# A change to a kernel

A Trainium2 kernel in Tile for eight cores. Each change is traced through the code before it is run; then its result is given, and at the end why.

## The inputs

From the reference program:

~~~python
D_MODEL = 1024
BATCH = 1
SEQ = 256
DEPTH = 1
GMLP_WIDTH = D_MODEL
GMLP_GROUPS = 4
GMLP_CHUNK = 128
N_HEADS = 8
HEAD_DIM = D_MODEL // N_HEADS
ATTN_WIDTH = N_HEADS * HEAD_DIM
MOBA_BLOCK = 256
MOBA_TOPK = 3
MOBA_QCHUNK = 16
N_EXPERTS = 32
TOP_K = 4
D_EXPERT = D_MODEL
SWIGLU_LIMIT = 7.0
SWIGLU_ALPHA = 1.702
MOE_BLOCK = 256
LN_EPS = 1e-5
DEEPNORM_ALPHA = (2 * DEPTH) ** 0.25
DEEPNORM_BETA = (8 * DEPTH) ** -0.25
IN_SPLITS = (GMLP_WIDTH, GMLP_WIDTH, ATTN_WIDTH, ATTN_WIDTH, ATTN_WIDTH, D_MODEL, D_MODEL)
IN_COLS = sum(IN_SPLITS)
kernel_name = "hybrid_gmlp_moba_moe_deepnorm"
_drawn_inputs = setup_float32
def setup_float32(seed: int = 0) -> dict:
    key = jax.random.key(0)
    ks = jax.random.split(key, 24)
    f32 = jnp.float32
    def nrm(k, shape, scale):
        return jax.random.normal(k, shape, f32) * scale
    D, L, E, F = D_MODEL, DEPTH, N_EXPERTS, D_EXPERT
    C, G = GMLP_CHUNK, GMLP_GROUPS
    return {
        "x": nrm(ks[0], (BATCH, SEQ, D), 1.0),
        "ln_in_g": 1.0 + nrm(ks[1], (D,), 0.02),
        "ln_in_b": nrm(ks[2], (D,), 0.02),
        "w_in": nrm(ks[3], (L, D, IN_COLS), D ** -0.5),
        "gmlp_ln_g": 1.0 + nrm(ks[4], (L, GMLP_WIDTH), 0.02),
        "gmlp_ln_b": nrm(ks[5], (L, GMLP_WIDTH), 0.02),
        "w_spatial": nrm(ks[6], (L, G, C, C), C ** -0.5),
        "b_spatial": 1.0 + nrm(ks[7], (L, G, C), 0.02),
        "w_branch_a": nrm(ks[8], (L, GMLP_WIDTH, D), GMLP_WIDTH ** -0.5),
        "w_branch_b": nrm(ks[9], (L, ATTN_WIDTH, D), ATTN_WIDTH ** -0.5),
        "w_out": nrm(ks[10], (L, D, D), DEEPNORM_BETA * D ** -0.5),
        "ln_mix_g": 1.0 + nrm(ks[11], (L, D), 0.02),
        "ln_mix_b": nrm(ks[12], (L, D), 0.02),
        "w_router": nrm(ks[13], (L, D, E), D ** -0.5),
        "b_router": nrm(ks[14], (L, E), 0.01),
        "w_up": nrm(ks[15], (L, E, D, 2 * F), D ** -0.5),
        "b_up": nrm(ks[16], (L, E, 2 * F), 0.01),
        "w_down": nrm(ks[17], (L, E, F, D), DEEPNORM_BETA * F ** -0.5),
        "b_down": nrm(ks[18], (L, E, D), 0.01),
        "ln_ffn_g": 1.0 + nrm(ks[19], (L, D), 0.02),
        "ln_ffn_b": nrm(ks[20], (L, D), 0.02),
    }
def setup_float32(seed=0):
    import zlib
    import numpy as np
    out = dict(_drawn_inputs(seed))
    spreads = {}
    factors = {'gmlp_ln_g': 74.075,
     'gmlp_ln_b': 79.767,
     'b_spatial': 58.538,
     'b_router': 3.477,
     'b_up': 8.0,
     'b_down': 8.0,
     'ln_ffn_g': 23.04,
     'ln_ffn_b': 23.807}
    for name, (base, spread) in spreads.items():
        noise = np.random.default_rng([zlib.crc32(name.encode()), seed]).standard_normal(out[name].shape)
        drawn = base * np.exp(spread * noise) if base else spread * noise
        out[name] = __import__('jax').numpy.asarray(drawn.astype(out[name].dtype))
    for name, factor in factors.items():
        out[name] = (out[name] * factor).astype(out[name].dtype)
    return out
def setup_inputs():
    return {k: jnp.asarray(v).astype(jnp.bfloat16) for k, v in setup_float32(0).items()}
~~~

## The kernel

This version passes the check below.

~~~python
from concourse import mybir
import concourse.bass as bass
C8 = ("core_a", "core_b", "hbm")
C4 = ("core_a", "core_b")
GROUPS = [list(range(8))]
BF = mybir.dt.bfloat16
FH = mybir.dt.float16
F32 = mybir.dt.float32
I32 = mybir.dt.int32
ALU = mybir.AluOpType
ACTF = mybir.ActivationFunctionType
ET = mybir.EngineType
AX = mybir.AxisListType
EPS = 1e-5
ALPHA = 2.0 ** 0.25
YS = 1.0 / 64.0
DEPTH = 4
NWARM = 13
def input_shard_spec():
    return {
        "gmlp_ln_g": (None, C8),
        "gmlp_ln_b": (None, C8),
        "w_spatial": (None, C4, None, None),
        "b_spatial": (None, C4, None),
        "w_branch_a": (None, None, C8),
        "w_branch_b": (None, None, C8),
        "w_out": (None, C8, None),
        "w_up": (None, C8, None, None),
        "b_up": (None, C8, None),
        "w_down": (None, C8, None, None),
        "b_down": (None, C8, None),
    }
def kernel(tc, ins, outs):
    nc = tc.nc
    v, s, g, pe, sy = nc.vector, nc.scalar, nc.gpsimd, nc.tensor, nc.sync
    with (
        tc.sbuf_pool(name="wts", bufs=1) as wp,
        tc.sbuf_pool(name="keep", bufs=1) as kp,
        tc.sbuf_pool(name="work", bufs=2) as rp,
        tc.psum_pool(name="ps", bufs=1) as pp,
    ):
        _body(tc, nc, v, s, g, pe, sy, wp, kp, rp, pp, ins, outs)
def _body(tc, nc, v, s, g, pe, sy, wp, kp, rp, pp, ins, outs):
    KB = 1024
    def PA():
        return pp.tile([128, 512], F32, name="pa", tag="A", bufs=4)
    def PB(dt=F32):
        return pp.tile([128, 2048 // mybir.dt.size(dt)], dt, name="pb", tag="B", bufs=4)
    def K(shape, dt, name):
        return kp.tile(shape, dt, name=name)
    def nbytes(shape, dt):
        n = mybir.dt.size(dt)
        for d in shape[1:]:
            n *= d
        return (n + 31) // 32 * 32
    off = [144 * KB]
    off2 = [144 * KB]
    def EA(shape, dt, name):
        off[0] -= nbytes(shape, dt)
        assert off[0] >= 96 * KB, off[0]
        return wp.tile(shape, dt, name=name, offset=off[0])
    def EB(shape, dt, name):
        off2[0] -= nbytes(shape, dt)
        assert off2[0] >= 124 * KB, off2[0]
        return wp.tile(shape, dt, name=name, offset=off2[0])
    pid = nc.partition_id(engines=[ET.SP, ET.Pool])
    xt = [EA([128, 1024], BF, f"x{t}") for t in range(2)]
    xh = [EA([128, 1024], FH, f"xh{t}") for t in range(2)]
    x = ins["x"][0]
    for t in range(2):
        sy.dma_start(out=xt[t][:], in_=x[t * 128:(t + 1) * 128, :])
    rows = EA([81, 128], BF, "rows")
    NT = 7
    win = [EA([128, 8, 128], BF, f"win{i}") for i in range(NT)]
    wb = EA([128, 8, 128], BF, "wb")
    xo = EA([128, 256], BF, "xo")
    def xo_load(t):
        sy.dma_start(
            out=xo[t * 64:(t + 1) * 64, :],
            in_=x[bass.ds(pid * 16 + t * 128, 16), :].rearrange("p (q c) -> q p c", q=4),
        )
    s.dma_start(out=rows[0:8, :], in_=ins["ln_in_g"][:].rearrange("(k c) -> k c", c=128))
    s.dma_start(out=rows[8:16, :], in_=ins["ln_in_b"][:].rearrange("(k c) -> k c", c=128))
    s.dma_start(out=rows[16:80, :], in_=ins["b_up"][0].rearrange("e (j c) -> (e j) c", c=128))
    s.dma_start(out=rows[80:81, :], in_=ins["gmlp_ln_g"][:, :])
    wsp = EA([128, 128], BF, "wsp")
    crow = EA([1, 256], BF, "crow")
    grow = EA([4, 6, 256], BF, "grow")
    wr = EA([128, 8, 32], BF, "wr")
    br = EA([1, 32], BF, "br")
    bd = K([4, 1024], BF, "bd")
    wa = EA([128, 8, 128], BF, "wa")
    wo = EA([128, 1024], BF, "wo")
    s.dma_start(out=wb[:], in_=ins["w_branch_b"][0].rearrange("(p k) c -> p k c", k=8))
    s.dma_start(out=wr[:], in_=ins["w_router"][0].rearrange("(k p) e -> p k e", p=128))
    def grow_load(en, i):
        k = ("ln_in_g", "ln_in_b", "ln_mix_g", "ln_mix_b", "ln_ffn_g", "ln_ffn_b")[i]
        a = ins[k][:] if len(ins[k].shape) == 1 else ins[k][0]
        en.dma_start(out=grow[:, i, :], in_=a.rearrange("(q c) -> q c", q=4))
    wv = ins["w_in"][0].rearrange("(k p) (s c) -> p k s c", p=128, s=NT)
    for n, i in enumerate((1, 0, 2, 3, 4, 5, 6)):
        sy.dma_start(out=win[i][:], in_=wv[:, :, i, bass.ds(pid * 128, 128)])
        if n == 1:
            sy.dma_start(out=wsp[:], in_=ins["w_spatial"][0, 0])
        if n in (1, 2):
            xo_load(n - 1)
        if n in (4, 5):
            grow_load(sy, n)
    sy.dma_start(out=wa[:], in_=ins["w_branch_a"][0].rearrange("(p k) c -> p k c", k=8))
    sy.dma_start(out=wo[:], in_=ins["w_out"][0])
    ident = K([128, 128], FH, "ident")
    v.memset(ident[:], 0.0)
    g.affine_select(out=ident[:], in_=ident[:], compare_op=ALU.not_equal, fill=1.0, base=0, pattern=[[-1, 128]], channel_multiplier=1)
    identb = K([128, 128], BF, "identb")
    v.tensor_copy(out=identb[:], in_=ident[:])
    mhalf = K([128, 2], F32, "mhalf")
    v.memset(mhalf[:], -0.5)
    junk = K([128, 1], F32, "junk")
    v.memset(junk[:], 0.0)
    s.activation(out=junk[:], in_=junk[:], func=ACTF.Gelu)
    mneg = K([128, 128], BF, "mneg")
    v.memset(mneg[:], 0.0)
    g.affine_select(out=mneg[:], in_=mneg[:], compare_op=ALU.is_ge, fill=1e30, base=0, pattern=[[-1, 128]], channel_multiplier=1)
    g.dma_start(out=crow[0:1, 0:128], in_=ins["gmlp_ln_b"][:, :])
    g.dma_start(out=crow[0:1, 128:256], in_=ins["b_spatial"][0])
    for i in range(4):
        grow_load(g, i)
    g.dma_start(out=br[:], in_=ins["b_router"][:, :])
    g.dma_start(out=bd[:], in_=ins["b_down"][0])
    wz = wp.tile([128, 512], BF, name="wz", offset=0)
    v.memset(wz[:], 0.0)
    pw = PA()
    for _ in range(NWARM):
        pe.matmul(pw[:], lhsT=wz[:, 0:128], rhs=wz[:], start=True, stop=True)
    stream = []
    Wg, Wu, Wd = {}, {}, {}
    def pace():
        n = len(stream)
        if n > DEPTH:
            tc.add_manual_dep(
                stream[-1].ins,
                stream[n - 1 - DEPTH].ins.name,
                mybir.DependencyInfo(mybir.DependencyClass.Sync, mybir.DependencyReason.DATA),
                reason="pace",
            )
    def load_expert(e):
        base = (e % 3) * 48 * KB
        up = ins["w_up"][0, e].rearrange("(k p) (h c n) -> p k h c n", p=128, h=2, c=4)
        fine = e < 2
        for c in range(4):
            for h, W in ((0, Wg), (1, Wu)):
                t = wp.tile([128, 8, 256], BF, name=f"w{h}{e}_{c}", offset=base + (2 * c + h) * 4 * KB)
                W[e, c] = t
                for k in ((0, 4), (4, 8)) if fine else ((0, 8),):
                    stream.append(sy.dma_start(out=t[:, k[0]:k[1], :], in_=up[:, k[0]:k[1], h, c, :]))
                    pace()
        if e == 3:
            for hh in range(2):
                for i in range(2):
                    t = wp.tile([128, 4, 512], BF, name=f"wd{e}_{hh}{i}", offset=base + (32 + (2 * hh + i) * 4) * KB)
                    src = ins["w_down"][0, e, i * 512:(i + 1) * 512, hh * 512:(hh + 1) * 512].rearrange("(j p) n -> p j n", p=128)
                    for j in range(4):
                        Wd[e, 4 * i + j, hh] = t[:, j, :]
                    for j in ((0, 2), (2, 4)) if hh and i else ((0, 4),):
                        stream.append(sy.dma_start(out=t[:, j[0]:j[1], :], in_=src[:, j[0]:j[1], :]))
                        pace()
            return
        for i in range(4):
            t = wp.tile([128, 2, 1024], BF, name=f"wd{e}_{i}", offset=base + (32 + i * 4) * KB)
            for j in range(2):
                for hh in range(2):
                    Wd[e, 2 * i + j, hh] = t[:, j, hh * 512:(hh + 1) * 512]
            for j in ((0, 1), (1, 2)) if fine else ((0, 2),):
                stream.append(
                    sy.dma_start(
                        out=t[:, j[0]:j[1], :],
                        in_=ins["w_down"][0, e, i * 256 + j[0] * 128:i * 256 + j[1] * 128, :].rearrange("(j p) n -> p j n", p=128),
                    )
                )
                pace()
    st_m = K([128, 2, 2], F32, "st_m")
    st_r = K([128, 8, 4], F32, "st_r")
    ya_m = K([128, 256], FH, "ya_m")
    yb_m = K([128, 256], FH, "yb_m")
    ya_r = EA([128, 8, 256], FH, "ya_r")
    yb_r = EA([128, 8, 256], FH, "yb_r")
    p_m = EB([128, 2, 1024], FH, "p_m")
    p_r = K([128, 2, 1024], FH, "p_r")
    h_m = K([128, 256], BF, "h_m")
    h_r = K([128, 2, 1024], BF, "h_r")
    G_m = K([32, 32], F32, "G_m")
    G_r = K([128, 2, 4], F32, "G_r")
    f_r = p_r
    o_m = K([128, 256], BF, "o_m")
    o_r = h_r
    shared = [st_r, ya_r, yb_r, p_r, h_r, G_r]
    with tc.collective(replica_groups=GROUPS, shared_outs=[t[:] for t in shared], sems=14) as cc:
        sems = list(cc.sems)
        def xchg(dst, src, i, src_ap=None, **kw):
            inc = cc.remote_dma_broadcast_einops(
                dst[:], src[:] if src_ap is None else src_ap, remote_sem=sems[i], **kw)
            cc.wait_inc(sems[i], inc, acquire=[dst[:]])
        cols = K([128, 81], F32, "cols")
        ptr = PB(BF)
        pe.transpose(ptr[:, 0:81], rows[:], identb[0:81, 0:81])
        v.tensor_copy(out=cols[:], in_=ptr[:, 0:81])
        for _ in range(4):
            pe.matmul(pw[:], lhsT=wz[:, 0:128], rhs=wz[:], start=True, stop=True)
        hT = EA([128, 8, 2, 128], FH, "hT")
        for t in range(2):
            bs = rp.tile([128, 2, 6], F32, name="bs")
            for i in range(2):
                v.bn_stats(out=bs[:, i, :], in_=xt[t][:, i * 512:(i + 1) * 512])
            mv = rp.tile([128, 2], F32, name="mv")
            v.bn_aggr(out=mv[:], in_=bs[:])
            rs = rp.tile([128, 1], F32, name="rs")
            v.tensor_scalar(out=rs[:], in0=mv[:, 1:2], scalar1=EPS, scalar2=None, op0=ALU.add)
            g.tensor_tensor(out=rs[:], in0=rs[:], in1=mhalf[:, 0:1], op=ALU.pow)
            v.tensor_scalar(out=xh[t][:], in0=xt[t][:], scalar1=mv[:, 0:1], scalar2=rs[:], op0=ALU.subtract, op1=ALU.mult)
        pk = [PB(FH) for _ in range(2)]
        for t in range(2):
            for k in range(8):
                o = pk[k // 4][:].rearrange("p (k t n) -> p k t n", k=4, t=2)[:, k % 4, t, :]
                pe.transpose(o, xh[t][:, k * 128:(k + 1) * 128], ident[:])
        for k in range(8):
            o = hT[:, k].rearrange("p t n -> p (t n)")
            i = pk[k // 4][:].rearrange("p (k n) -> p k n", k=4)[:, k % 4, :]
            if k < 4:
                v.tensor_scalar(out=o, in0=i, scalar1=cols[:, k:k + 1], scalar2=cols[:, 8 + k:9 + k], op0=ALU.mult, op1=ALU.add)
            else:
                s.activation(out=o, in_=i, func=ACTF.Identity, bias=cols[:, 8 + k:9 + k], scale=cols[:, k:k + 1])
        def projT(i):
            p = PA()
            for k in range(8):
                pe.matmul(p[:, 0:256], lhsT=win[i][:, k, :], rhs=hT[:, k].rearrange("p t n -> p (t n)"), start=(k == 0), stop=(k == 7))
            return p
        def projN(i):
            p = PA()
            for t in range(2):
                for k in range(8):
                    pe.matmul(p[:, t * 128:(t + 1) * 128], lhsT=hT[:, k, t, :], rhs=win[i][:, k, :], start=(k == 0), stop=(k == 7))
            return p
        va = EA([128, 2, 128], F32, "va")
        p = projN(1)
        s.activation(out=va[:].rearrange("p t c -> p (t c)"), in_=p[:, 0:256], func=ACTF.Gelu)
        for t in range(2):
            bs = rp.tile([128, 6], F32, name="bs1")
            v.bn_stats(out=bs[:], in_=va[:, t, :])
            v.bn_aggr(out=st_m[:, t, :], in_=bs[:])
            v.scalar_tensor_tensor(out=st_m[:, t, 1:2], in0=st_m[:, t, 0:1], scalar=st_m[:, t, 0:1], in1=st_m[:, t, 1:2], op0=ALU.mult, op1=ALU.add)
        v.tensor_scalar(out=st_m[:, :, 1:2], in0=st_m[:, :, 1:2], scalar1=EPS, scalar2=None, op0=ALU.add)
        xchg(st_r, st_m, 0, src_ap=st_m[:].rearrange("p t m -> p (t m)"), repeat="R p f -> S p R f")
        uT = K([128, 256], F32, "uT")
        p = projT(0)
        s.activation(out=uT[:], in_=p[:, 0:256], func=ACTF.Gelu)
        qT = EA([128, 256], FH, "qT")
        p = projT(2)
        v.tensor_scalar(out=qT[:], in0=p[:, 0:256], scalar1=-(128.0 ** -0.5), scalar2=None, op0=ALU.mult)
        kT = EA([128, 256], FH, "kT")
        p = projT(3)
        s.copy(out=kT[:], in_=p[:, 0:256])
        vt = EA([128, 2, 128], FH, "vt")
        p = projN(4)
        v.tensor_copy(out=vt[:].rearrange("p t c -> p (t c)"), in_=p[:, 0:256])
        sc = []
        for t in range(2):
            p = PB()
            pe.matmul(p[:, 0:128 * (t + 1)], lhsT=qT[:, t * 128:(t + 1) * 128], rhs=kT[:, 0:128 * (t + 1)], start=True, stop=False)
            pe.matmul(p[:, t * 128:t * 128 + 128], lhsT=identb[:], rhs=mneg[:], start=False, stop=True)
            sc.append(p)
        ex = EB([128, 2, 256], FH, "ex")
        D = EB([128, 2, 128], FH, "D")
        for t in range(2):
            n = 128 * (t + 1)
            mn = rp.tile([128, 1], F32, name="mn")
            v.tensor_reduce(out=mn[:], in_=sc[t][:, 0:n], axis=AX.X, op=ALU.min)
            sm = rp.tile([128, 1], F32, name="sm")
            s.activation(out=ex[:, t, 0:n], in_=sc[t][:, 0:n], func=ACTF.Exp, bias=mn[:], scale=-1.0, accum_out=sm[:])
            v.reciprocal(out=sm[:], in_=sm[:])
            v.tensor_scalar(out=D[:, t, :], in0=ident[:], scalar1=sm[:], scalar2=None, op0=ALU.mult)
        PT0 = EB([128, 256], FH, "PT0")
        PT1 = EB([128, 128], FH, "PT1")
        p = PB()
        pe.matmul(p[:, 0:128], lhsT=ex[:, 0, 0:128], rhs=D[:, 0, :], start=True, stop=True)
        pe.matmul(p[:, 128:256], lhsT=ex[:, 1, 0:128], rhs=D[:, 1, :], start=True, stop=True)
        pe.matmul(p[:, 256:384], lhsT=ex[:, 1, 128:256], rhs=D[:, 1, :], start=True, stop=True)
        v.tensor_copy(out=PT0[:], in_=p[:, 0:256])
        v.tensor_copy(out=PT1[:], in_=p[:, 256:384])
        p = PB()
        pe.matmul(p[:, 0:256], lhsT=vt[:, 0, :], rhs=PT0[:], start=True, stop=False)
        pe.matmul(p[:, 128:256], lhsT=vt[:, 1, :], rhs=PT1[:], start=False, stop=True)
        v.tensor_copy(out=yb_m[:], in_=p[:, 0:256])
        xchg(yb_r, yb_m, 2, repeat="R (c k) f -> S (R c) k f", sizes={"k": 8})
        gts = []
        for i, scl in ((5, 0.5), (6, 0.5 * YS)):
            p = projT(i)
            th = EB([128, 256], F32, f"th{i}")
            s.activation(out=th[:], in_=p[:, 0:256], func=ACTF.Tanh, scale=0.5)
            v.tensor_scalar(out=th[:], in0=th[:], scalar1=1.0, scalar2=scl, op0=ALU.add, op1=ALU.mult)
            gts.append(th)
        g.affine_select(out=wsp[:], in_=wsp[:], compare_op=ALU.is_ge, fill=0.0, base=0, pattern=[[-1, 128]], channel_multiplier=1)
        p = PB(BF)
        pe.transpose(p[:, 0:128], wsp[:], identb[:])
        wT = EB([128, 128], BF, "wT")
        v.tensor_copy(out=wT[:], in_=p[:, 0:128])
        onec = K([128, 1], BF, "onec")
        v.memset(onec[:], 1.0)
        p = PB()
        pe.matmul(p[0:1, 0:128], lhsT=onec[:], rhs=wT[:], start=True, stop=True)
        rsum = K([1, 128], F32, "rsum")
        s.copy(out=rsum[:], in_=p[0:1, 0:128])
        crf = K([1, 256], F32, "crf")
        v.tensor_copy(out=crf[:], in_=crow[:])
        onef = K([1, 128], F32, "onef")
        v.memset(onef[:], 1.0)
        p = PB()
        pe.matmul(p[:, 0:128], lhsT=crf[0:1, 0:128], rhs=rsum[:], start=True, stop=False)
        pe.matmul(p[:, 0:128], lhsT=onef[:], rhs=crf[0:1, 128:256], start=False, stop=True)
        Rb = EB([128, 2, 128], F32, "Rb")
        for t in range(2):
            s.copy(out=Rb[:, t, :], in_=p[:, 0:128])
        mall = K([128, 2, 2], F32, "mall")
        v.tensor_reduce(out=mall[:].rearrange("p t m -> p (t m)"), in_=st_r[:].rearrange("p r f -> p f r"), axis=AX.X, op=ALU.add)
        v.tensor_scalar(out=mall[:], in0=mall[:], scalar1=0.125, scalar2=None, op0=ALU.mult)
        v2 = K([128, 2], F32, "v2")
        v.tensor_tensor(out=v2[:], in0=mall[:, :, 0], in1=mall[:, :, 0], op=ALU.mult)
        v.tensor_tensor(out=v2[:], in0=v2[:], in1=mall[:, :, 1], op=ALU.subtract)
        v.tensor_scalar(out=v2[:], in0=v2[:], scalar1=-1.0, scalar2=EPS, op0=ALU.mult, op1=ALU.max)
        g.tensor_tensor(out=v2[:], in0=v2[:], in1=mhalf[:], op=ALU.pow)
        vn = EB([128, 2, 128], FH, "vn")
        p = PB()
        for t in range(2):
            v.tensor_scalar(out=vn[:, t, :], in0=va[:, t, :], scalar1=mall[:, t, 0:1], scalar2=v2[:, t:t + 1], op0=ALU.subtract, op1=ALU.mult)
            pe.matmul(p[:, t * 128:(t + 1) * 128], lhsT=vn[:, t, :], rhs=wT[:], start=True, stop=True)
        vs = EB([128, 256], F32, "vs")
        v.scalar_tensor_tensor(out=vs[:], in0=p[:, 0:256], scalar=cols[:, 80:81], in1=Rb[:].rearrange("p t c -> p (t c)"), op0=ALU.mult, op1=ALU.add)
        v.scalar_tensor_tensor(out=ya_m[:], in0=vs[:], scalar=YS, in1=uT[:], op0=ALU.mult, op1=ALU.mult)
        xchg(ya_r, ya_m, 1, repeat="R (c k) f -> S (R c) k f", sizes={"k": 8})
        identf = K([128, 128], F32, "identf")
        v.tensor_copy(out=identf[:], in_=ident[:])
        b0 = K([128, 32], FH, "b0")
        b1 = K([128, 32], FH, "b1")
        v.memset(b0[:], 0.0)
        v.memset(b1[:], 0.0)
        b0f = K([128, 16], F32, "b0f")
        v.tensor_reduce(out=b0f[:], in_=identf[:].rearrange("p (r q) -> p q r", r=8), axis=AX.X, op=ALU.add)
        v.tensor_copy(out=b0[:, 0:16], in_=b0f[:])
        v.tensor_copy(out=b1[:, 16:32], in_=b0[:, 0:16])
        bq = K([128, 2, 4, 16], F32, "bq")
        for t in range(2):
            v.tensor_reduce(
                out=bq[:, t, 0, :], in_=identf[:, t * 64:(t + 1) * 64].rearrange("k (q p) -> k p q", q=4),
                axis=AX.X, op=ALU.add)
        v.tensor_scalar(out=bq[:, :, 0, :], in0=bq[:, :, 0, :], scalar1=0.25, scalar2=None, op0=ALU.mult)
        for q in range(1, 4):
            v.tensor_copy(out=bq[:, :, q, :], in_=bq[:, :, 0, :])
        bsel = K([4, 128], BF, "bsel")
        v.memset(bsel[:], 1.0)
        bs4 = bsel[:].rearrange("k (t q p) -> k t q p", t=2, q=4)
        g.affine_select(out=bs4, in_=bs4, compare_op=ALU.is_equal, fill=0.0, base=0, pattern=[[0, 2], [1, 4], [0, 16]], channel_multiplier=-1)
        epsr = K([1, 2], F32, "epsr")
        v.memset(epsr[:, 0:1], 0.0)
        v.memset(epsr[:, 1:2], EPS)
        gains = K([128, 6, 256], BF, "gains")
        for i in range(3):
            p = PB()
            pe.matmul(p[:], lhsT=bsel[:], rhs=grow[:, 2 * i:2 * i + 2, :].rearrange("q i c -> q (i c)"), start=True, stop=True)
            s.copy(out=gains[:, 2 * i:2 * i + 2, :].rearrange("q i c -> q (i c)"), in_=p[:])
        bqs = K([128, 128], F32, "bqs")
        v.tensor_scalar(out=bqs[:], in0=bq[:].rearrange("k t q p -> k (t q p)"), scalar1=1.0 / 256.0, scalar2=None, op0=ALU.mult)
        def ln_own(src, sq, gi, out, square=True):
            if square:
                xs = rp.tile([128, 256], FH, name="xs", bufs=1)
                v.scalar_tensor_tensor(out=xs[:], in0=src, scalar=1.0, in1=src, op0=ALU.mult, op1=ALU.mult, accum_out=sq[:, 1:2])
            p = PB()
            pe.matmul(p[:, 0:2], lhsT=onef[:], rhs=epsr[:], start=True, stop=False)
            pe.matmul(p[:, 0:2], lhsT=bqs[:], rhs=sq[:], start=False, stop=True)
            m2 = rp.tile([128, 1], F32, name="m2")
            v.tensor_scalar(out=m2[:], in0=p[:, 0:1], scalar1=p[:, 0:1], scalar2=-1.0, op0=ALU.mult, op1=ALU.mult)
            rs = rp.tile([128, 1], F32, name="rso")
            v.tensor_scalar(out=rs[:], in0=m2[:], scalar1=p[:, 1:2], scalar2=EPS, op0=ALU.add, op1=ALU.max)
            g.tensor_tensor(out=rs[:], in0=rs[:], in1=mhalf[:, 0:1], op=ALU.pow)
            xn = rp.tile([128, 256], F32, name="xn", bufs=1)
            v.scalar_tensor_tensor(out=xn[:], in0=src, scalar=p[:, 0:1], in1=gains[:, 2 * gi, :], op0=ALU.subtract, op1=ALU.mult)
            v.scalar_tensor_tensor(out=out, in0=xn[:], scalar=rs[:], in1=gains[:, 2 * gi + 1, :], op0=ALU.mult, op1=ALU.add)
        sq0 = K([128, 2], F32, "sq0")
        v.tensor_reduce(out=sq0[:, 0:1], in_=xo[:], axis=AX.X, op=ALU.add)
        h0 = K([128, 256], F32, "h0")
        ln_own(xo[:], sq0, 0, h0[:])
        v.tensor_scalar(out=h0[:], in0=h0[:], scalar1=ALPHA, scalar2=None, op0=ALU.mult)
        wrf = EB([128, 8, 32], F32, "wrf")
        v.tensor_copy(out=wrf[:], in_=wr[:])
        brf = K([1, 32], F32, "brf")
        v.tensor_copy(out=brf[:], in_=br[:])
        pb_ = PA()
        for k in range(8):
            pe.matmul(pb_[:, 0:256], lhsT=wb[:, k, :], rhs=yb_r[:, k, :], start=(k == 0), stop=(k == 7))
        mb = EB([128, 256], F32, "mb")
        v.tensor_tensor(out=mb[:], in0=pb_[:, 0:256], in1=gts[1][:], op=ALU.mult)
        pa_ = PA()
        for k in range(8):
            pe.matmul(pa_[:, 0:256], lhsT=wa[:, k, :], rhs=ya_r[:, k, :], start=(k == 0), stop=(k == 7))
        ma = EB([128, 256], F32, "ma")
        mT = EB([128, 256], FH, "mT")
        v.tensor_tensor(out=ma[:], in0=pa_[:, 0:256], in1=gts[0][:], op=ALU.mult)
        v.tensor_tensor(out=mT[:], in0=ma[:], in1=mb[:], op=ALU.add)
        for t in range(2):
            for hh in range(2):
                p = PA()
                pe.matmul(p[:], lhsT=mT[:, t * 128:(t + 1) * 128], rhs=wo[:, hh * 512:(hh + 1) * 512], start=True, stop=True)
                o = p_m[:, t, hh * 512:(hh + 1) * 512]
                if hh == 0:
                    v.tensor_copy(out=o, in_=p[:])
                else:
                    s.copy(out=o, in_=p[:])
        xchg(p_r, p_m, 3, rearrange="R (S p) t n -> S (R p) t n")
        def fold(src, parts=((0, 0), (0, 1), (1, 0), (1, 1)), p=None, first=True):
            p = PB() if p is None else p
            for t, a in parts:
                j = t * 2 + a
                for h_, bm in ((0, b0), (1, b1)):
                    q = 2 * a + h_
                    pe.matmul(
                        p[32 * j:32 * j + 32, 0:256], lhsT=bm[:], rhs=src[:, t, q * 256:(q + 1) * 256],
                        start=(first and h_ == 0), stop=(h_ == 1), skip_group_check=not first)
            return p
        p = fold(p_r)
        h1 = K([128, 256], F32, "h1")
        sq1 = K([128, 2], F32, "sq1")
        v.scalar_tensor_tensor(out=h1[:], in0=p[:, 0:256], scalar=1.0 / YS, in1=h0[:], op0=ALU.mult, op1=ALU.add, accum_out=sq1[:, 0:1])
        h2 = K([128, 256], F32, "h2")
        ln_own(h1[:], sq1, 1, h2[:])
        s.copy(out=h_m[:], in_=h2[:])
        inc = cc.remote_dma_broadcast_einops(
            h_r[:], h_m[:], remote_sem=sems[4], repeat="R (t q p) c -> S (R p) t (q c)", sizes={"t": 2, "q": 4})
        cc.wait_inc(sems[4], inc, acquire=[h_r[:]])
        p = PB()
        for i in range(2):
            pe.transpose(p[:, i * 128:(i + 1) * 128], h2[:, i * 128:(i + 1) * 128], identf[:])
        h2T = EB([128, 2, 4, 32], F32, "h2T")
        for i in range(2):
            (v.tensor_copy if i == 0 else s.copy)(
                out=h2T[:, i].rearrange("c q (t p) -> c t q p", t=2),
                in_=p[:, i * 128:(i + 1) * 128].rearrange("c (t q p) -> c t q p", t=2, q=4),
            )
        p = PB()
        for i in range(2):
            for q in range(4):
                pe.matmul(p[0:32, 0:32], lhsT=h2T[:, i, q, :], rhs=wrf[:, q * 2 + i, :], start=(q == 0 and i == 0), stop=False)
        pe.matmul(p[0:32, 0:32], lhsT=onef[0:1, 0:32], rhs=brf[:], start=False, stop=True)
        pw2 = PA()
        for _ in range(7):
            pe.matmul(pw2[:], lhsT=identb[:], rhs=h_r[:, 0, 0:512], start=True, stop=True)
        lg = K([32, 32], F32, "lg")
        v.tensor_copy(out=lg[:], in_=p[0:32, 0:32])
        t8 = K([32, 8], F32, "t8")
        v.max(out=t8[:], in_=lg[:])
        nm = K([32, 1], F32, "nm")
        v.tensor_scalar(out=nm[:], in0=t8[:, 0:1], scalar1=-1.0, scalar2=None, op0=ALU.mult)
        eg = K([32, 32], F32, "eg")
        s.activation(out=eg[:], in_=lg[:], func=ACTF.Exp, bias=nm[:])
        gsum = K([32, 1], F32, "gsum")
        v.scalar_tensor_tensor(out=eg[:], in0=lg[:], scalar=t8[:, 3:4], in1=eg[:], op0=ALU.is_ge, op1=ALU.mult, accum_out=gsum[:])
        v.reciprocal(out=gsum[:], in_=gsum[:])
        v.tensor_scalar(out=G_m[:], in0=eg[:], scalar1=gsum[:], scalar2=None, op0=ALU.mult)
        inc = cc.remote_dma_broadcast_einops(
            G_r[:], G_m[:], remote_sem=sems[5], rearrange="R (t p) (S e) -> S (R p) t e", sizes={"t": 2, "S": 8})
        cc.wait_inc(sems[5], inc, acquire=[G_r[:]])
        s.activation(out=junk[0:32, :], in_=eg[:, 0:1], func=ACTF.Silu)
        v.tensor_scalar(out=h2[:], in0=h2[:], scalar1=ALPHA, scalar2=None, op0=ALU.mult)
        for e in range(4):
            load_expert(e)
        uinc = K([128, 128], FH, "uinc")
        v.memset(uinc[:], 1.0)
        g.affine_select(out=uinc[:], in_=uinc[:], compare_op=ALU.is_ge, fill=0.0, base=0, pattern=[[1, 128]], channel_multiplier=-1)
        ones = K([128, 128], FH, "ones")
        v.memset(ones[:], 1.0)
        iota1 = K([128, 384], FH, "iota1")
        for o_ in (0, 64):
            g.iota(iota1[:, o_:384 if o_ else 64], pattern=[[1, 320 if o_ else 64]], base=1, channel_multiplier=0, allow_small_or_imprecise_dtypes=True)
        colu = K([128, 4, 8], F32, "colu")
        v.tensor_scalar(
            out=colu[:], in0=cols[:, 16:80].rearrange("p (e j) -> p e j", e=4)[:, :, 8:16],
            scalar1=7.0, scalar2=None, op0=ALU.add,
        )
        XeT = [K([128, 8, 256], BF, f"XeT{i}") for i in range(2)]
        ST = K([128, 2, 3, 256], FH, "ST")
        Dg = K([128, 2, 2, 128], FH, "Dg")
        A = K([128, 8, 320], FH, "actT")
        v.memset(A[:, :, 256:320], 0.0)
        ye0 = K([128, 512], BF, "ye0")
        ye = K([128, 2, 1024], BF, "ye")
        GG = [K([128, 2, 256], FH, f"gg{i}") for i in range(2)]
        RL = [K([128, 2, 256], FH, f"rl{i}") for i in range(2)]
        SG = [K([128, 2, 256], FH, f"sg{i}") for i in range(2)]
        for t_ in SG + RL:
            v.memset(t_[:], 0.0)
        m = K([128, 2, 4], FH, "m")
        v.tensor_scalar(out=m[:], in0=G_r[:], scalar1=0.0, scalar2=None, op0=ALU.is_gt)
        ppos = PB()
        pe.matmul(ppos[:, 0:8], lhsT=uinc[:], rhs=m[:].rearrange("p t e -> p (t e)"), start=True, stop=False)
        pe.matmul(ppos[:, 4:8], lhsT=ones[:], rhs=m[:, 0, :], start=False, stop=True)
        pcnt = PB()
        for t in range(2):
            pe.matmul(pcnt[0:1, 0:4], lhsT=ones[:, 0:1], rhs=m[:, t, :], start=(t == 0), stop=(t == 1))
        ci = K([1, 12], I32, "ci")
        cf = K([1, 8], F32, "cf")
        v.tensor_scalar(out=ci[:, 0:4], in0=pcnt[0:1, 0:4], scalar1=32.0, scalar2=None, op0=ALU.max)
        for b in range(2):
            v.tensor_scalar(out=cf[:, 4 * b:4 * b + 4], in0=pcnt[0:1, 0:4], scalar1=64.5 + 128 * b, scalar2=511.0, op0=ALU.is_gt, op1=ALU.mult)
        v.tensor_scalar(out=ci[:, 4:12], in0=cf[:], scalar1=1.0, scalar2=None, op0=ALU.add)
        pos = K([128, 2, 4], F32, "pos")
        v.tensor_tensor(out=pos[:].rearrange("p t e -> p (t e)"), in0=ppos[:, 0:8], in1=m[:].rearrange("p t e -> p (t e)"), op=ALU.mult)
        G16 = K([128, 2, 4], FH, "G16")
        Gs = K([128, 2, 4], F32, "Gs")
        S = K([128, 4, 2, 384], BF, "S")
        def build_S(e):
            for t in range(2):
                v.tensor_scalar(out=S[:, e, t, :], in0=iota1[:], scalar1=pos[:, t, e:e + 1], scalar2=None, op0=ALU.is_equal)
        with tc.manual_schedule(engines={ET.PE, ET.Activation, ET.DVE, ET.Pool}):
            R1 = {}
            ENG = (("pe", pe, ET.PE), ("s", s, ET.Activation), ("v", v, ET.DVE))
            _, vals = nc.values_load_multi_w_load_instructions(
                ci[0:1, :], engines=[x_[2] for x_ in ENG], min_val=1, max_val=512,
                skip_runtime_bounds_check_because="the counts are clamped to 32..256 tokens and the widths are 1 or 512 by construction")
            def regs(e):
                for nm_, en, _et in ENG:
                    n = vals[e]
                    R1[nm_, "n", e] = en.shape_register(e)
                    en.move_shape([R1[nm_, "n", e]], [[(1, n)]])
                    if nm_ != "pe":
                        R1[nm_, "x", e] = en.shape_register(8 + e)
                        en.move_shape([R1[nm_, "x", e]], [[(1, n), (256, 2)]])
            def regs2(e):
                for b in (1, 2):
                    for nm_, en, _et in ENG:
                        R1[nm_, b, e] = en.shape_register(16 + 2 * e + b - 1)
                        en.move_shape([R1[nm_, b, e]], [[(1, vals[4 * b + e])]])
            def dyn(ap, who, kind, e):
                return ap.shape_from_register(R1[who, kind, e])
            def gather(e):
                for kk in range(4):
                    p = PB()
                    for k2 in range(2):
                        k = kk * 2 + k2
                        for t in range(2):
                            pe.matmul(
                                dyn(p[:, k2 * 256:(k2 + 1) * 256], "pe", "n", e), lhsT=h_r[:, t, k * 128:(k + 1) * 128],
                                rhs=dyn(S[:, e, t, 64:320], "pe", "n", e), start=(t == 0), stop=(t == 1))
                    o = XeT[e % 2][:, 2 * kk:2 * kk + 2, :]
                    i = p[:].rearrange("p (k n) -> p k n", k=2)
                    if kk % 2 == 0:
                        v.tensor_copy(out=dyn(o, "v", "x", e), in_=dyn(i, "v", "x", e))
                    else:
                        s.activation(out=dyn(o, "s", "x", e), in_=dyn(i, "s", "x", e), func=ACTF.Copy)
            def diag(e):
                for t in range(2):
                    v.tensor_scalar(out=Dg[:, e % 2, t, :], in0=ident[:], scalar1=Gs[:, t, e:e + 1], scalar2=None, op0=ALU.mult)
            def slots(e):
                p, q = PB(), PB()
                for t in range(2):
                    cs = slice(t * 128, (t + 1) * 128)
                    for o, lt in (
                        (p[:, cs], S[:, e, t, 0:128]),
                        (q[:, cs], S[:, e, t, 128:256]),
                        (q[:, 256 + t * 128:256 + (t + 1) * 128], S[:, e, t, 256:384]),
                    ):
                        pe.matmul(o, lhsT=lt, rhs=Dg[:, e % 2, t, :], start=True, stop=True)
                v.tensor_copy(out=ST[:, e % 2, 0, :], in_=p[:, 0:256])
                s.copy(out=ST[:, e % 2, 1:3, :].rearrange("p b n -> p (b n)"), in_=q[:])
            def fill(p, n):
                for _ in range(n):
                    pe.matmul(p[:], lhsT=identb[:], rhs=h_r[:, 0, 0:512], start=True, stop=True, skip_group_check=True)
            def up(e):
                pend = None
                def finish(c):
                    i = c % 2
                    v.tensor_scalar(out=dyn(RL[i][:], "v", "x", e), in0=dyn(RL[i][:], "v", "x", e), scalar1=14.0, scalar2=-6.0, op0=ALU.min, op1=ALU.add)
                    v.tensor_tensor(out=A[:, 2 * c:2 * c + 2, 0:256], in0=SG[i][:], in1=RL[i][:], op=ALU.mult)
                for c in range(4):
                    i = c % 2
                    pgu = []
                    for W in (Wg, Wu):
                        p = PB()
                        if e == 3 and c:
                            fill(p, 3)
                        for jj in range(2):
                            for k in range(8):
                                pe.matmul(
                                    dyn(p[:, jj * 256:(jj + 1) * 256], "pe", "n", e),
                                    lhsT=W[e, c][:, k, jj * 128:(jj + 1) * 128],
                                    rhs=dyn(XeT[e % 2][:, k, :], "pe", "n", e), start=(k == 0), stop=(k == 7))
                        pgu.append(p)
                    for jj in range(2):
                        j = 2 * c + jj
                        v.tensor_scalar(
                            out=dyn(GG[i][:, jj, :], "v", "n", e), in0=dyn(pgu[0][:, jj * 256:(jj + 1) * 256], "v", "n", e),
                            scalar1=cols[:, 16 + e * 16 + j:17 + e * 16 + j], scalar2=7.0, op0=ALU.add, op1=ALU.min)
                    for jj in range(2):
                        j = 2 * c + jj
                        s.activation(
                            out=dyn(RL[i][:, jj, :], "s", "n", e), in_=dyn(pgu[1][:, jj * 256:(jj + 1) * 256], "s", "n", e),
                            func=ACTF.Relu, bias=colu[:, e, j:j + 1])
                    s.activation(out=dyn(SG[i][:], "s", "x", e), in_=dyn(GG[i][:], "s", "x", e), func=ACTF.Silu, scale=1.702)
                    if c == 0 and e < 3:
                        regs(e + 1)
                        regs2(e + 1)
                    if c == 2:
                        if e < 3:
                            gather(e + 1)
                        else:
                            combine(e - 1)
                            slots(e)
                    if pend is not None:
                        finish(pend)
                    pend = c
                finish(pend)
            def more(e, p, b, j, hh):
                pe.matmul(
                    dyn(p[:], "pe", b, e), lhsT=A[:, j, 128 * b - 64:128 * b + 64],
                    rhs=dyn(Wd[e, j, hh], "pe", b, e), start=(j == 0), stop=(j == 7))
            def down(e):
                for b, hh in ((1, 0), (1, 1), (2, 0), (2, 1)):
                    p = PB()
                    for j in range(8):
                        more(e, p, b, j, hh)
                    o, i = ye[:, b - 1, hh * 512:(hh + 1) * 512], p[:]
                    if hh == 0:
                        v.tensor_copy(out=dyn(o, "v", b, e), in_=dyn(i, "v", b, e))
                    else:
                        s.activation(out=dyn(o, "s", b, e), in_=dyn(i, "s", b, e), func=ACTF.Copy)
                p0 = PB()
                for j in range(8):
                    for hh in range(2):
                        pe.matmul(p0[64 * hh:64 * hh + 64, :], lhsT=A[:, j, 0:64], rhs=Wd[e, j, hh], start=(j == 0), stop=(j == 7))
                v.tensor_copy(out=ye0[:], in_=p0[:])
            f_m = [[wp.tile([128, 512], FH, name=f"f_m{t}{hh}", offset=(48 + 2 * t + hh) * KB) for hh in range(2)] for t in range(2)]
            def send_half(hh):
                for t in range(2):
                    if t:
                        s.copy(out=f_m[t][hh][:], in_=Y[t][hh][:])
                    else:
                        v.tensor_copy(out=f_m[t][hh][:], in_=Y[t][hh][:])
                for t in (1, 0):
                    o = f_r[:, t, hh * 512:(hh + 1) * 512]
                    inc = cc.remote_dma_broadcast_einops(
                        o, f_m[t][hh][:], remote_sem=sems[6 + 2 * t + hh], rearrange="R (S p) n -> S (R p) n")
                    cc.wait_inc(sems[6 + 2 * t + hh], inc, acquire=[o])
            yz = wp.tile([128, 2, 512], BF, name="yz", offset=52 * KB)
            def down_half(hh):
                e = 3
                p0 = [PB() for _ in range(2)]
                q = [PB() for _ in range(2)]
                for js in ((0, 1, 2, 3), (4, 5), (6, 7)) if hh else ((0, 1, 2, 3), (4, 5, 6, 7)):
                    for j in js:
                        for b in (1, 2):
                            more(e, q[b - 1], b, j, hh)
                    for j in js:
                        for n in range(2):
                            pe.matmul(
                                p0[n][64 * n:64 * n + 64, 0:256], lhsT=A[:, j, 0:64],
                                rhs=Wd[e, j, hh][:, n * 256:(n + 1) * 256], start=(j == 0), stop=(j == 7))
                s.copy(out=yz[0:64, hh, 0:256], in_=p0[0][0:64, 0:256])
                v.tensor_copy(out=yz[64:128, hh, 256:512], in_=p0[1][64:128, 0:256])
                for b in (1, 2):
                    v.tensor_copy(
                        out=dyn(ye[:, b - 1, hh * 512:(hh + 1) * 512], "v", b, e), in_=dyn(q[b - 1][:], "v", b, e))
                for t in range(2):
                    pe.matmul(
                        Y[t][hh][:], lhsT=ST[:, e % 2, 0, t * 128:(t + 1) * 128], rhs=yz[:, hh, :],
                        start=False, stop=False, skip_group_check=True)
                for t in range(2):
                    rest(e, t, hh)
                send_half(hh)
            def rest(e, t, hh):
                for b in (1, 2):
                    pe.matmul(
                        dyn(Y[t][hh][:], "pe", b, e), lhsT=ST[:, e % 2, b, t * 128:(t + 1) * 128],
                        rhs=dyn(ye[:, b - 1, hh * 512:(hh + 1) * 512], "pe", b, e),
                        start=False, stop=(e == 3 and b == 2), skip_group_check=True)
            def combine(e):
                for t in range(2):
                    for hh in range(2):
                        pe.matmul(
                            Y[t][hh][:], lhsT=ST[64 * hh:64 * hh + 64, e % 2, 0, t * 128:(t + 1) * 128],
                            rhs=ye0[64 * hh:64 * hh + 64, :], start=False, stop=False, skip_group_check=True)
                    for hh in range(2):
                        rest(e, t, hh)
            regs(0)
            build_S(0)
            gather(0)
            v.tensor_copy(out=G16[:], in_=G_r[:])
            v.tensor_scalar(out=Gs[:], in0=G_r[:], scalar1=1.0 / 1.702, scalar2=None, op0=ALU.mult)
            for e in range(1, 4):
                build_S(e)
            regs2(0)
            p = PB(FH)
            for t in range(2):
                pe.transpose(p[0:4, t * 128:(t + 1) * 128], G16[:, t, :], ident[:])
            GT = K([4, 256], FH, "GT")
            s.copy(out=GT[:], in_=p[0:4, 0:256])
            diag(0)
            slots(0)
            Y = [[PA() for _ in range(2)] for _ in range(2)]
            for e in range(4):
                up(e)
                if e == 0:
                    for t in range(2):
                        for hh in range(2):
                            pe.matmul(Y[t][hh][:], lhsT=GT[:, t * 128:(t + 1) * 128], rhs=bd[:, hh * 512:(hh + 1) * 512], start=True, stop=False, skip_group_check=True)
                if 0 < e < 3:
                    combine(e - 1)
                if 0 < e < 3:
                    slots(e)
                if e < 3:
                    diag(e + 1)
                    down(e)
                if e == 2:
                    v.memset(yz[:], 0.0)
            for hh in range(2):
                down_half(hh)
            pf = [PB() for _ in range(2)]
            for p in pf:
                pe.matmul(p[:, 0:256], lhsT=identf[:], rhs=h2[:], start=True, stop=False, skip_group_check=True)
        sq2 = K([128, 2], F32, "sq2")
        for hh in range(2):
            for t in (1, 0):
                for p in pf:
                    fold(f_r, ((t, hh),), p, False)
        xs = rp.tile([128, 256], FH, name="xs", bufs=1)
        s.activation(out=xs[:], in_=pf[1][:, 0:256], func=ACTF.Square, accum_out=sq2[:, 1:2])
        v.tensor_reduce(out=sq2[:, 0:1], in_=pf[0][:, 0:256], axis=AX.X, op=ALU.add)
        ln_own(pf[0][:, 0:256], sq2, 2, o_m[:], False)
        for t in range(2):
            for hh in range(2):
                o = o_r[:, t, hh * 512:(hh + 1) * 512]
                j = t * 64 + hh * 32
                inc = cc.remote_dma_broadcast_einops(
                    o, o_m[j:j + 32, :], remote_sem=sems[10 + 2 * t + hh],
                    repeat="R (q p) c -> S (R p) (q c)", sizes={"q": 2})
                cc.wait_inc(sems[10 + 2 * t + hh], inc, acquire=[o])
    for t in range(2):
        for hh in range(2):
            cs = slice(hh * 512, (hh + 1) * 512)
            sy.dma_start(out=outs[0][0, t * 128:(t + 1) * 128, cs], in_=o_r[:, t, cs])
~~~

## The check

Each version is built for the chip and then run in the instruction-level simulator with its race detector on. The run must end, and the outputs must be finite and agree with the reference within bounds. A version can fail by a data race, a semaphore race, a deadlock, NaN or inf, wrong values, a read of memory that it has not written, or a refusal by the build. The simulator fills memory that was never written with NaN and refuses most reads of bytes that still belong to an earlier tile. Tile gives a tile its slot at its first write; tiles of one tag take their slots in the order in which the code first writes them, while other ready work may be reordered; a deadlock over slots is found when the kernel is built. The race detector takes semaphore waits and drains, with what follows from them, as order. Queue order serves between TensorE's matmuls and transposes, except in the row-tile case below; on another engine it does not order a compute instruction's write after an earlier compute instruction's read, whatever the distance. It also counts as data races, when nothing orders them, two engines on one PSUM bank and 32-partition quadrant, reads included; two matmuls from different row tiles of one tiling mode into one bank and quadrant; and two Pool instructions in which different Q7 cores both read or both write the same 16 partitions, the cores being counted from each operand's start partition. A wait on an engine's compute instruction covers its earlier compute instructions. Most reads of SBUF or PSUM bytes last written under another tensor's name are refused, padding included.

## Change 1, to the kernel above

~~~diff
--- before.py
+++ after.py
@@ -368,10 +368,9 @@
             s.copy(out=gains[:, 2 * i:2 * i + 2, :].rearrange("q i c -> q (i c)"), in_=p[:])
         bqs = K([128, 128], F32, "bqs")
         v.tensor_scalar(out=bqs[:], in0=bq[:].rearrange("k t q p -> k (t q p)"), scalar1=1.0 / 256.0, scalar2=None, op0=ALU.mult)
-        def ln_own(src, sq, gi, out, square=True):
-            if square:
-                xs = rp.tile([128, 256], FH, name="xs", bufs=1)
-                v.scalar_tensor_tensor(out=xs[:], in0=src, scalar=1.0, in1=src, op0=ALU.mult, op1=ALU.mult, accum_out=sq[:, 1:2])
+        def ln_own(src, sq, gi, out):
+            xs = rp.tile([128, 256], FH, name="xs", bufs=1)
+            v.scalar_tensor_tensor(out=xs[:], in0=src, scalar=1.0, in1=src, op0=ALU.mult, op1=ALU.mult, accum_out=sq[:, 1:2])
             p = PB()
             pe.matmul(p[:, 0:2], lhsT=onef[:], rhs=epsr[:], start=True, stop=False)
             pe.matmul(p[:, 0:2], lhsT=bqs[:], rhs=sq[:], start=False, stop=True)
@@ -414,15 +413,13 @@
                 else:
                     s.copy(out=o, in_=p[:])
         xchg(p_r, p_m, 3, rearrange="R (S p) t n -> S (R p) t n")
-        def fold(src, parts=((0, 0), (0, 1), (1, 0), (1, 1)), p=None, first=True):
+        def fold(src, parts=((0, 0), (0, 1), (1, 0), (1, 1)), p=None):
             p = PB() if p is None else p
             for t, a in parts:
                 j = t * 2 + a
                 for h_, bm in ((0, b0), (1, b1)):
                     q = 2 * a + h_
-                    pe.matmul(
-                        p[32 * j:32 * j + 32, 0:256], lhsT=bm[:], rhs=src[:, t, q * 256:(q + 1) * 256],
-                        start=(first and h_ == 0), stop=(h_ == 1), skip_group_check=not first)
+                    pe.matmul(p[32 * j:32 * j + 32, 0:256], lhsT=bm[:], rhs=src[:, t, q * 256:(q + 1) * 256], start=(h_ == 0), stop=(h_ == 1))
             return p
         p = fold(p_r)
         h1 = K([128, 256], F32, "h1")
@@ -646,32 +643,31 @@
                     inc = cc.remote_dma_broadcast_einops(
                         o, f_m[t][hh][:], remote_sem=sems[6 + 2 * t + hh], rearrange="R (S p) n -> S (R p) n")
                     cc.wait_inc(sems[6 + 2 * t + hh], inc, acquire=[o])
-            yz = wp.tile([128, 2, 512], BF, name="yz", offset=52 * KB)
-            def down_half(hh):
+            def down_half(hh, F):
                 e = 3
-                p0 = [PB() for _ in range(2)]
+                p0 = PB()
                 q = [PB() for _ in range(2)]
                 for js in ((0, 1, 2, 3), (4, 5), (6, 7)) if hh else ((0, 1, 2, 3), (4, 5, 6, 7)):
                     for j in js:
                         for b in (1, 2):
                             more(e, q[b - 1], b, j, hh)
                     for j in js:
-                        for n in range(2):
-                            pe.matmul(
-                                p0[n][64 * n:64 * n + 64, 0:256], lhsT=A[:, j, 0:64],
-                                rhs=Wd[e, j, hh][:, n * 256:(n + 1) * 256], start=(j == 0), stop=(j == 7))
-                s.copy(out=yz[0:64, hh, 0:256], in_=p0[0][0:64, 0:256])
-                v.tensor_copy(out=yz[64:128, hh, 256:512], in_=p0[1][64:128, 0:256])
+                        n = j % 2
+                        pe.matmul(
+                            p0[64 * n:64 * n + 64, :], lhsT=A[:, j, 0:64],
+                            rhs=Wd[e, j, hh], start=(j < 2), stop=(j >= 6))
+                    fill(F, 2 if js[0] == 0 else 1)
+                s.copy(out=ye0[:], in_=p0[:])
                 for b in (1, 2):
                     v.tensor_copy(
                         out=dyn(ye[:, b - 1, hh * 512:(hh + 1) * 512], "v", b, e), in_=dyn(q[b - 1][:], "v", b, e))
                 for t in range(2):
                     pe.matmul(
-                        Y[t][hh][:], lhsT=ST[:, e % 2, 0, t * 128:(t + 1) * 128], rhs=yz[:, hh, :],
+                        Y[t][hh][:], lhsT=ST[:, e % 2, 0, t * 128:(t + 1) * 128], rhs=ye0[:],
                         start=False, stop=False, skip_group_check=True)
-                for t in range(2):
                     rest(e, t, hh)
                 send_half(hh)
+                fill(F, 4 if hh else 1)
             def rest(e, t, hh):
                 for b in (1, 2):
                     pe.matmul(
@@ -715,22 +711,16 @@
                 if e < 3:
                     diag(e + 1)
                     down(e)
-                if e == 2:
-                    v.memset(yz[:], 0.0)
+            F = PB()
             for hh in range(2):
-                down_half(hh)
-            pf = [PB() for _ in range(2)]
-            for p in pf:
-                pe.matmul(p[:, 0:256], lhsT=identf[:], rhs=h2[:], start=True, stop=False, skip_group_check=True)
+                down_half(hh, F)
         sq2 = K([128, 2], F32, "sq2")
+        pf = PB()
         for hh in range(2):
             for t in (1, 0):
-                for p in pf:
-                    fold(f_r, ((t, hh),), p, False)
-        xs = rp.tile([128, 256], FH, name="xs", bufs=1)
-        s.activation(out=xs[:], in_=pf[1][:, 0:256], func=ACTF.Square, accum_out=sq2[:, 1:2])
-        v.tensor_reduce(out=sq2[:, 0:1], in_=pf[0][:, 0:256], axis=AX.X, op=ALU.add)
-        ln_own(pf[0][:, 0:256], sq2, 2, o_m[:], False)
+                fold(f_r, ((t, hh),), pf)
+        v.scalar_tensor_tensor(out=h1[:], in0=pf[:, 0:256], scalar=1.0, in1=h2[:], op0=ALU.mult, op1=ALU.add, accum_out=sq2[:, 0:1])
+        ln_own(h1[:], sq2, 2, o_m[:])
         for t in range(2):
             for hh in range(2):
                 o = o_r[:, t, hh * 512:(hh + 1) * 512]
~~~

### Trace

1. The hunks, in order.
 - `ln_own` loses `square`; `xs` (bufs=1) and `sq[:, 1:2]` are always written.
 - `fold` loses `first`; `start=(h_ == 0)`, with no skip flag.
 - `down_half(hh, F)`: `yz` (wp, 52 KB) is gone. `p0` is one tag-B tile. Even `j` go to partitions 0:64 and odd `j` to 64:128, 512 columns wide. Dummy matmuls go into `F`. `ye0` replaces `yz`, and `rest` is folded into the `t` loop.
 - Main loop: the `yz` memset is dropped and `F = PB()` is added. The two `pf` tiles and their `identf` matmuls are dropped.
 - Tail: one `pf`, then `h1 = pf + h2` with accumulation into `sq2[:, 0:1]`, then `ln_own(h1[:], sq2, 2, o_m[:])`.

2. Is the j-split sum right? The matmul is `p0[64*n:64*n+64, :]` with `n = j % 2`, `start=(j < 2)`, `stop=(j >= 6)`. Trips: j=0 starts rows 0:64, j=1 starts rows 64:128, j=3 adds to 64:128, j=6 and j=7 stop the two. Each half holds four of the eight products for the same 64 slots. The reader is `ST[:, e % 2, 0, t*128:(t+1)*128]` with K=128. ST block 0 comes from `S[:, e, t, 0:128]`. In `iota1`, columns 0:64 hold 1..64 and columns 64:384 restart at 1, so columns 64:128 also hold 1..64. Rows 0:64 and 64:128 of ST are therefore equal, and the product adds the even and odd sums. The value is the full one.

3. Do the starts clear each other's bits? The Trainium skill's PSUM page gives the zero region as the bank times the written quadrants. j=0 clears quadrants 0 and 1; j=1 clears 2 and 3. They are disjoint, and each first matmul in its quadrants is the start. For hh=1 the order (0..3), (4,5), (6,7) keeps j=0 and j=1 first. The lhsT has 128 partitions, so there is one row tile and two column tiles. No row-tile conflict arises.

4. Are `p0` and `ye0` fully written before being read? `s.copy(out=ye0[:], in_=p0[:])` reads 128x512; both halves write 512 columns. `A[:, j, 0:64]` beyond the token count holds finite data because `SG` and `RL` were zeroed, and ST has zero weight there. The output is bf16 in SBUF on ScalarE, which is legal. The memset of `yz` was needed only for its unwritten quarters, and its only readers are gone.

5. Does the reuse of `ye0` race? Its earlier readers are the matmuls of `combine(2)`, called inside `up(3)` at c=2. Its earlier writer is VectorE in `down(2)`. ScalarE then writes it for hh=0, PE reads it for both t, and ScalarE writes it again for hh=1. These are tracked tile accesses across engines, so write-after-read waits are generated. Closed.

6. Do the tag-B slots run out? First writes for hh=0 are q[0], q[1], p0, F: four slots. F stays live until the last fill. For hh=1, q[0], q[1] and p0 need three slots. The hh=0 ones are released by two VectorE copies and the ScalarE copy, all depending only on earlier PE work. Rotation also lands on those three. Then `pf` takes F's slot or a free one, and `ln_own` takes another. Earlier `up(3)` and `slots(3)` tiles are drained by reads already issued. No cycle.

7. Is F a hazard? It is written by PE only, whole bank, `start=True, stop=True`, and never read, like `pw2`. Its bank differs from those of p0, q and Y while it is live, so no other engine touches it. Operands `identb` and `h_r[:, 0, 0:512]` were written long before.

8. The fills read `h_r`, and `o_r = h_r` is later a remote destination. Can a peer write it under a fill? The fill after `send_half(0)` precedes the Y matmuls of hh=1 on PE, so the f_m copies of half 1 cover it. The fill of 4 after `send_half(1)` stands after them: PE issues it once the last Y matmul is issued, while the f_m copies wait only for Y. A peer's broadcast to `o_r` needs this core's f_m halves but, by data alone, not those four fills. On the local side, `cc.wait_inc(..., acquire=[o])` makes `o` a tracked write, and this core's own chain goes through `fold` on PE, behind the fills. For peers, closure requires that the collective's ready signals cover the destination's last local readers. The collective is said to have ready signals that peers wait for, but the printed lines do not show whether they are raised per transfer or only once. The Trainium skill does not say. This stays a residual risk, confined to `h_r[:, 0, 0:512]`. In time, the four matmuls take about a microsecond, while a peer's write follows a DMA, folds, an LN and another DMA.

9. Do the Y accumulations keep their order and flags? Y was started with `GT`/`bd` at e=0. Here every matmul has `start=False`, and the stop sits at e=3, b=2 in `rest`. Running `Y, rest` per t instead of all Y then rest changes only the order of sums. `send_half(hh)` reads `Y[t][hh]` after both; hh=1 targets other banks. The ye slices of each half are written by VectorE before `rest`.

10. Tail `fold`: calls (t,hh) = (1,0),(0,0),(1,1),(0,1) give j = 2,0,3,1, four different quadrants. Each starts with b0 and adds b1, with output 32 partitions by 256. No start touches another quadrant. Removing `skip_group_check` matches closed groups: start at h_=0, stop at h_=1 in one call. `pf` is complete before the VectorE read, by tracked dependency.

11. Residual value: formerly `identf @ h2 + fold`. Now `pf*1.0 + h2`, with `h2` already multiplied by ALPHA. These are the same number. `h1` last served in `ln_own(h1[:], sq1, ...)`, all earlier VectorE reads, and Tile orders the write. The op has one PSUM input and one SBUF input. `accum_out` gives the row sum in `sq2[:, 0:1]`, and `ln_own` writes the square sum in `sq2[:, 1:2]`; both columns exist before the matmul with `bqs`. Both inputs of the square are `h1`, starting in the same quadrant. `xs` is FH: h1 squared could overflow fp16 only above about 255. The weights give h1 far smaller values (a normalised h2 plus expert outputs), and the passing version also wrote the square of the same quantity into an FH `xs`. The sum itself goes out in fp32.

12. Names: `first=False` and `square=False` have no remaining callers. `F` is passed in both calls. `fill` is defined inside the same block. `f_m` at 48..52 KB is unchanged.

13. Weighing: arithmetic, slots, banks and flags close. The riskiest new access is the final `fill(F, 4 if hh else 1)` reading `h_r` before peers' output broadcast. Local order closes it through `acquire=[o]`, while the peer side rests on the collective's ready signals. If those do not cover it, the failure is a data race. The forecast is a pass, with that as the alternative.

Verdict before the run: it passes the check (chance of passing: 75 in 100).

### Result

The version failed with a data race.

~~~text
concourse.bass_interp.WorkerRaceCondition: Worker process crashed during simulation: 1 (exit code 1), 2 (exit code 1), 3 (exit code 1), 4 (exit code 1), 5 (exit code 1), 6 (exit code 1), 7 (exit code 1), 8 (exit code 1)
Worker 1 raised bass_rust.RaceCondition: Multi-core race on h_r_204: prior op issued by core 0, current op issued by core 7 (detected on core 0)
WRITE(h_r_204) without proper synchronization with prior op READ(h_r_204) which is core 0 PE instruction #2099, but this WRITE is only synchronized with core 0 PE instructions through #2091.
Prior Instruction I-2119 :  PE Matmult out=[dt.float32@pb_2023_set:[[512, 128], [1, 512]]] in=[dt.bfloat16@h_r_204_set:[[2048, 128], [1, 512]], dt.bfloat16@identb_159_set:[[128, 128], [1, 128]]] start_tensor_calc=True stop_tensor_calc=True tile_size=(128, 128) tile_position=(0, 0) ldweights=False  layer=timed_kernel
Current Instruction I-2145 :  PL RemoteDMABroadcastHostgenTriggerAnt wait:S[DVE_88]>=227 out=[dt.bfloat16@h_r_204_set:[[2048, 128], [1, 512]]] in=[dt.bfloat16@o_m_207_set:[[256, 32], [1, 256]]] contiguous_bytes=512 remote_sem=111 remote_sem_name=collective_10_88 local_sem_update=SyncUpdate(sync_type='semaphore', id=138, ant_name='DMAHOSTGEN3_88', update_mode='sem-add-imm', update_value=16, update_reg=None) src_stride_d=0 src_stride_i=4194304 src_stride_j=262144 dst_stride_s=4194304 dst_stride_i=512 dst_stride_j=262144 dim_i=2 dim_j=16 dst_shared=False cce=0 cce_dtype=0 replica_group_size=8 por [cut]
Prior Instruction Traceback:
File "kernel.py", line 42, in kernel
_body(tc, nc, v, s, g, pe, sy, wp, kp, rp, pp, ins, outs)
File "kernel.py", line 716, in _body
down_half(hh, F)
File "kernel.py", line 670, in down_half
fill(F, 4 if hh else 1)
File "kernel.py", line 570, in fill
pe.matmul(p[:], lhsT=identb[:], rhs=h_r[:, 0, 0:512], start=True, stop=True, skip_group_check=True)
Cu
~~~

## Trying a fix

Step 8 found this. Core 0's PE #2099, in `fill(F, 4 if hh else 1)`, reads `h_r_204`; core 7's `o_m` broadcast writes it, ordered only after PE #2091. A repair needs fills to read a local tile never rewritten; `gains` serves, mending every `fill` call.

~~~diff
--- before.py
+++ after.py
@@ -568,5 +568,5 @@
             def fill(p, n):
                 for _ in range(n):
-                    pe.matmul(p[:], lhsT=identb[:], rhs=h_r[:, 0, 0:512], start=True, stop=True, skip_group_check=True)
+                    pe.matmul(p[:], lhsT=identb[:], rhs=gains[:, 0:2, :].rearrange("q i c -> q (i c)"), start=True, stop=True, skip_group_check=True)
             def up(e):
                 pend = None
~~~

No `fill` touches `h_r` any more; its remaining PE readers, `pw2` and `gather`, precede the last Y matmuls. The slice of `gains` is 512 bf16 columns, written by one ScalarE copy before the experts and only read afterwards, and no peer writes it. It adds no tile or slot. The remaining risk is a second fault behind the race, in the `ye0` reuse or the single `pf`; both trace as ordered, so a pass is likely. Chance of passing: 91 in 100.

The patched version passed the check.

The pass confirms that the fills' read of `h_r` was the fault; no chip ran the patched version. It cures the race and keeps every fill where the change put it. "A repair needs fills to read a local tile never rewritten" is too strong: the last fills could also stand ahead of the final `Y` matmuls, giving up their place behind the send. "mending every `fill` call" overstates it: the earlier calls were already ordered.

## Why change 1 failed

The deciding rule, in the message, is that a remote write must be ordered after the reader on the receiving core. `cc.wait_inc(..., acquire=[o])` orders the local core's later accesses; here it does not order the peer's write.

In the kernel before the change, the last readers of `h_r`, the `fill(p, 3)` calls in `up(3)`, precede the `Y` matmuls of `down_half`, so the sends of `f_m` cover them.

On a chip only the checker objects, because the fills overwrite `F`, which nothing ever reads, so torn input reaches no output.

The trace in hindsight. Step 8 found the exact pair and then let it go: the peer's write needs the `f_m` halves "but, by data alone, not those four fills". It left closure to ready signals that no printed line ties to the last reader, and offered elapsed time ("about a microsecond") as comfort. Time orders nothing for a race detector. Step 13 repeated the appeal to ready signals, and the forecast was a pass at 75.

The printed code sufficed: `send_half(hh)` stands before `fill(F, 4 if hh else 1)`, and this core sends nothing after those fills that a peer must receive before it sends `o_m`. The local chain through `fold` protects only this core's own send.

Step 11 asserted that `h1` stays far below 255 without computing it; its other ground, that the passing kernel also squares the same quantity into an FH `xs`, is the one that holds. Step 9 said that running `Y, rest` per t changes the order of sums. It does not: the two values of `t` go to different `Y` tiles, and each tile still receives the `ye0` matmul first and then `rest`, so only the issue order between the tiles changes. This is harmless to its conclusion. Steps 2 and 3, on which the value of the split sum rests, hold.

To carry over. When a change adds a read of a buffer that peers later overwrite, find the transfer from the reading core that each peer must receive before it writes, and check that this transfer waits for the new read. Elapsed time and this core's own acquire do not count.
